# A change to a kernel

A Trainium2 kernel in Tile. Each change is traced through the code before it is run; then its result is given, and at the end why.

## The inputs

From the reference program:

~~~python
D_MODEL = 1024
BATCH = 1
SEQ = 128
DEPTH = 2
DEC_BATCH = 1
DEC_SEQ = 512
PAST_LEN = 128
GRID_W = 64
N_MIXERS = 2
N_MLA = (DEPTH + 1) // 2
N_FOURIER = DEPTH // 2
N_HEADS = 8
QK_NOPE = 128
QK_ROPE = 64
V_DIM = 128
Q_LORA = 512
KV_LORA = 256
AXIS_FREQS = QK_ROPE // 4
ROPE_THETA = 10000.0
N_FGROUPS = 4
FGROUP_DIM = D_MODEL // N_FGROUPS
D_FF = 2816
N_MOD = 9
Q_BLOCK = 128
EPS = 1e-6
ATTN_SCALE = 1.0 / math.sqrt(QK_NOPE + QK_ROPE)
kernel_name = "mla_fnet_macaron_dit_step"
_drawn_inputs = setup_inputs
def setup_inputs(seed: int = 0) -> dict:
    key = jax.random.key(seed)
    ks = jax.random.split(key, 24)
    f32 = jnp.float32
    D = D_MODEL
    nrm = lambda k, shape, s: (jax.random.normal(k, shape, f32) * s)
    return {
        "x_prompt": nrm(ks[0], (BATCH, SEQ, D), 1.0),
        "x_sample": nrm(ks[1], (DEC_BATCH, DEC_SEQ, D), 1.0),
        "cache_ckv": nrm(ks[2], (DEC_BATCH, N_MLA, PAST_LEN, KV_LORA), 1.0),
        "cache_kpe": nrm(ks[3], (DEC_BATCH, N_MLA, PAST_LEN, QK_ROPE), 1.0),
        "c": nrm(ks[4], (DEC_BATCH, D), 1.0),
        "c_ctx": nrm(ks[5], (D,), 1.0),
        "w_mod": nrm(ks[6], (DEPTH, D, N_MOD * D), 0.5 * D ** -0.5),
        "b_mod": nrm(ks[7], (DEPTH, N_MOD * D), 0.01),
        "norm_g": 1.0 + nrm(ks[8], (DEPTH, 3, D), 0.05),
        "ffn_wg": nrm(ks[9], (DEPTH, 2, D, D_FF), D ** -0.5),
        "ffn_wu": nrm(ks[10], (DEPTH, 2, D, D_FF), D ** -0.5),
        "ffn_wd": nrm(ks[11], (DEPTH, 2, D_FF, D), D_FF ** -0.5),
        "mla_w_dq": nrm(ks[12], (N_MLA, D, Q_LORA), D ** -0.5),
        "mla_q_norm": 1.0 + nrm(ks[13], (N_MLA, Q_LORA), 0.05),
        "mla_w_uq": nrm(ks[14], (N_MLA, Q_LORA, N_HEADS * (QK_NOPE + QK_ROPE)), Q_LORA ** -0.5),
        "mla_w_dkv": nrm(ks[15], (N_MLA, D, KV_LORA + QK_ROPE), D ** -0.5),
        "mla_kv_norm": 1.0 + nrm(ks[16], (N_MLA, KV_LORA), 0.05),
        "mla_w_ukv": nrm(ks[17], (N_MLA, KV_LORA, N_HEADS * (QK_NOPE + V_DIM)), KV_LORA ** -0.5),
        "mla_w_o": nrm(ks[18], (N_MLA, N_HEADS * V_DIM, D), (N_HEADS * V_DIM) ** -0.5),
        "fourier_w": nrm(ks[19], (N_FOURIER, D, D), D ** -0.5),
        "fourier_b": nrm(ks[20], (N_FOURIER, D), 0.01),
        "final_norm": 1.0 + nrm(ks[21], (D,), 0.05),
    }
def setup_inputs(seed=0):
    import zlib
    import numpy as np
    out = dict(_drawn_inputs(seed))
    spreads = {}
    factors = {'cache_ckv': 6.644, 'cache_kpe': 8.0, 'b_mod': 3.95, 'mla_q_norm': 8.0, 'fourier_b': 8.0}
    for name, (base, spread) in spreads.items():
        noise = np.random.default_rng([zlib.crc32(name.encode()), seed]).standard_normal(out[name].shape)
        drawn = base * np.exp(spread * noise) if base else spread * noise
        out[name] = __import__('jax').numpy.asarray(drawn.astype(out[name].dtype))
    for name, factor in factors.items():
        out[name] = (out[name] * factor).astype(out[name].dtype)
    return out
~~~

## The kernel

This version passes the check below. Parts that the changes do not touch are left out, as marked.

~~~python
import math
from functools import partial
from contextlib import ExitStack
import numpy as np
import concourse.bass as bass
import concourse.tile as tile
from concourse import mybir
from concourse.masks import make_identity
from concourse._compat import with_exitstack
F32 = mybir.dt.float32
F32R = mybir.dt.float32r
I32 = mybir.dt.int32
# ... lines 13 to 17 left out
KT = D // P
# ... lines 19 to 21 left out
NA = 384
NB = NT - NA
# ... lines 24 to 32 left out
UNIT = 2048
RAW = 1024
# ... lines 35 to 46 left out
class Final:
    def __init__(self, k):
        self.k, self.acc, self.task, self.xg = k, [None, None], [None, None], [[], []]
    def feed(self, d, H):
        k = self.k
        x = k.xs(d, H)
        if d < KT - 1:
            self.acc[H] = k.add_square(self.acc[H], x, H)
        else:
            self.acc[H] = [self.acc[H], k.add_square(None, x, H)]
        t = k.half(H, F32)
        k.nc.scalar.activation(t, x, AF.Copy, scale=k.cst[:, C_FN + d : C_FN + d + 1])
        self.xg[H].append(t)
    def finish(self, H):
        self.task[H] = self.k.spawn(self.k.final(self.xg[H], self.acc[H], H))
class Units:
    def __init__(self, k):
        self.k = k
# ... lines 65 to 120 stand in the diff
            return (yield from self.load_sums(ap, cols, eng))
        nc = self.k.nc
        hi = self.k.wpool.tile([P, UNIT], F32R, tag="whi", name=self.k.name("whi"))
        lo = self.k.wpool.tile([P, UNIT], F32R, tag="wlo", name=self.k.name("wlo"))
        raws = []
        for c in range(0, cols, RAW):
            e = min(RAW, cols - c)
            raw = self.k.raw()
            nc.sync.dma_start(raw[:, :e], ap[:, c : c + e])
            raws.append((raw, c, e))
        for i, (raw, c, e) in enumerate(raws):
            yield 1500 if i else 4000
            nc.scalar.copy(hi[:, c : c + e], raw[:, :e])
            for o in range(0, e, 512):
                w = min(512, e - o)
                eng.tensor_tensor(
                    lo[:, c + o : c + o + w],
                    raw[:, o : o + w],
                    hi[:, c + o : c + o + w].bitcast(F32),
                    op=ALU.subtract,
                )
        return hi, lo
    def get(self):
        if not self.ready:
            self.prefetch()
        return self.ready.pop(0).join()
class Task:
    def __init__(self, k, gen):
# ... lines 149 to 154 left out
    def join(self):
        while not self.done:
# ... lines 157 to 160 left out
class Norm:
    def __init__(self, k, l, i):
# ... lines 163 to 170 left out
        self.pauses = [(6000, 5000), (8000, 6000)]
# ... lines 172 to 181 left out
    def scale(self, d, H):
        k, nc = self.k, self.k.nc
        sc = k.mod[self.l][3 * self.i + 1]
        x = k.xs(d, H)
        hi, lo = (k.tah(), k.tah()) if H == 0 else (k.tbh(), k.tbh())
        for cols, c in k.parts(H):
            s = sc[:, d, c : c + 1]
            nc.scalar.activation(hi[:, cols], x[:, cols], AF.Copy, scale=s)
            k.mark = nc.vector.scalar_tensor_tensor(
                lo[:, cols], x[:, cols], s, hi[:, cols].bitcast(F32), ALU.mult, ALU.subtract
            )
        self.h[H][d] = (hi, lo)
    def extend(self, d):
        nc = self.k.nc
        sh = self.k.mod[self.l][3 * self.i][:, d, :]
        cols = slice(NA, NX) if self.carrier == 0 else slice(NB, NY)
        hi, lo = self.h[self.carrier][d]
        nc.scalar.copy(hi[:, cols], sh)
        nc.gpsimd.tensor_tensor(lo[:, cols], sh, hi[:, cols].bitcast(F32), op=ALU.subtract)
    def square(self, d, H):
        self.acc[H] = self.k.add_square(self.acc[H], self.k.xs(d, H), H, self.adder)
    def finish(self, H):
        self.task[H] = self.k.spawn(self.k.rstd(self.acc[H], H, D, not self.columns, *self.pauses[H]))
    def later(self, H, pace=500):
        self.feeds[H] = self.k.spawn(self.feed_all(H, pace))
    def feed_all(self, H, pace):
        for d in range(KT):
            yield pace
            self.feed(d, H)
        self.finish(H)
    def get(self, H):
        if self.feeds[H] is not None:
            self.feeds[H].join()
        return self.h[H]
    def r(self, H):
        self.get(H)
        return self.task[H].join()
class PreNorm:
    def __init__(self, k, l, i):
        self.k, self.l, self.i = k, l, i
        self.h = []
        self.acc = [None, None]
        self.task = [None, None]
# ... lines 225 to 231 stand in the diff
            self.started = True
            k.need_mod((self.l, 3 * self.i), (self.l, 3 * self.i + 1))
        sq = k.add_square(None if d == KT - 1 else self.acc[H], k.xs(d, H), H)
        self.acc[H] = [self.acc[H], sq] if d == KT - 1 else sq
    def finish(self, H):
        self.task[H] = self.k.spawn(self.normalise(H))
    def later(self, H, pace=300):
        self.feeds[H] = self.k.spawn(self.feed_all(H, pace))
    def feed_all(self, H, pace):
        for d in range(KT):
            yield pace
            self.feed(d, H)
        self.finish(H)
    def start(self):
        self.open = True
    def normalise(self, H):
        k, nc = self.k, self.k.nc
        r = yield from k.rstd(self.acc[H], H, D, True, *self.pauses[H], False, k.bank2)
# ... lines 250 to 272 stand in the diff
            self.feeds[H].join()
        self.task[H].join()
        return [tuple(t[:, self.k.cols(H)] for t in h) for h in self.h]
    def sums(self):
        k, nc = self.k, self.k.nc
        self.get(1)
        self.forms = {n: [None] * 4 for n in ("B11", "B21", "B22", "T1", "T2", "T3", "T4")}
        first, second = slice(0, NH), slice(NH, NT)
        tt = lambda o, a, b, op: nc.vector.tensor_tensor(o, a, b, op=op)
        def whole(pair):
            hi, lo = pair
            t = k.ta(F32)[:, :NH]
            tt(t, hi.bitcast(F32), lo.bitcast(F32), ALU.add)
            return t
        def keep(name, j, t, pair=None):
            hi, lo = pair or (k.wide(k.tpool, "sum", w=NH) for _ in range(2))
            nc.scalar.copy(hi, t)
            tt(lo, t, hi.bitcast(F32), ALU.subtract)
            self.forms[name][j] = (hi, lo)
        part = lambda i, cols: tuple(t[:, cols] for t in self.h[i])
        for j in range(4):
            for name, i, cols in (("B11", j, first), ("B21", 4 + j, first), ("B22", 4 + j, second)):
                self.forms[name][j] = part(i, cols)
            t1 = whole(self.forms["B11"][j])
            b12 = whole(part(j, second))
            yield 1500
            tt(t1, b12, t1, ALU.subtract)
            keep("T1", j, t1)
            yield 1500
            b22 = whole(self.forms["B22"][j])
            tt(b12, b22, b12, ALU.subtract)
            keep("T3", j, b12)
            yield 1500
            tt(t1, b22, t1, ALU.subtract)
            keep("T2", j, t1)
            yield 1500
        while not self.free:
            yield 500
        for j in range(4):
            b21 = whole(self.forms["B21"][j])
            t2 = whole(self.forms["T2"][j])
            tt(b21, b21, t2, ALU.subtract)
            keep("T4", j, b21, part(j, second))
            yield 2000
class Kern:
# ... lines 318 to 327 left out
        self.rpool = ent(tc.tile_pool(name="rpool", bufs=3))
        self.wpool = ent(tc.tile_pool(name="wpool", bufs=3))
# ... lines 330 to 336 left out
    def name(self, s):
        self.n += 1
        return f"{s}_{self.n}"
    def raw(self):
        return self.rpool.tile([P, RAW], F32, tag="raw", name=self.name("raw"))
# ... lines 342 to 349 left out
    def half(self, H, dt=F32R):
# ... lines 351 to 357 left out
    def const(self, shape, name, dt=F32):
        return self.cpool.tile(shape, dt, tag=name, name=name)
    def open_pool(self, name, bufs, side="left"):
        guard = self.tc.tile_pool(name=self.name(name), bufs=bufs, side=side, reuse_waits="tile")
        self.stack.setdefault(side, []).append(guard)
        return guard.__enter__()
    def close_pools(self, n, side="left"):
        for _ in range(n):
            self.stack[side].pop().__exit__(None, None, None)
    def open_phase(self, name):
        return self.open_pool(name, 1, "right")
    def close_phase(self):
        self.close_pools(1, "right")
    def open_halves(self, na, nb, side="left"):
        self.apool = self.open_pool("apool", na, side)
        self.bpool = self.open_pool("bpool", nb, side)
    def open_last(self):
# ... lines 375 to 381 stand in the diff
        return pool.tile([P, w], dt, tag=tag, name=self.name(tag))
    @staticmethod
    def cols(H):
        if isinstance(H, str):
            return slice(0, NH) if H == "first" else slice(NH, NT)
        return slice(0, NA) if H == 0 else slice(NA, NT)
    def spawn(self, gen):
        t = Task(self, gen)
        self.tasks.append(t)
        t.step()
        return t
    def tick(self, ns):
        self.now += ns
        for t in list(self.tasks):
            while not t.done and t.wake <= self.now:
# ... lines 397 to 399 left out
    def mm3(self, out, terms, n, first=True, last=True, skip=False):
        mm = partial(self.nc.tensor.matmul, skip_group_check=skip)
        end = len(terms) - 1
        for i, ((wh, wl), (xh, xl)) in enumerate(terms):
# ... lines 404 to 408 left out
        self.last = 3 * n / 2.35
    def split(self, src, hi, lo, eng=None):
        self.nc.scalar.copy(hi, src)
        i = (eng or self.nc.vector).tensor_tensor(lo, src, hi.bitcast(F32), op=ALU.subtract)
        if eng is None:
# ... lines 414 to 416 left out
    def add_square(self, acc, src, H, eng=None):
        sq = self.half(H, F32)
        self.nc.scalar.activation(sq, src, AF.Square)
        if acc is None:
            return sq
        i = (eng or self.nc.gpsimd).tensor_tensor(acc, acc, sq, op=ALU.add)
        if eng is None:
            self.pmark = i
        return acc
    def rstd(self, acc, H, dim, bcast=True, lag=6000, gap=4200, copy=True, bank=None):
# ... lines 427 to 432 left out
        for j in range(nb):
            for i, a in enumerate(accs):
# ... lines 435 to 442 left out
        nc.vector.tensor_scalar(v, st[:, :nb], 1.0 / dim, EPS, ALU.mult, ALU.add)
# ... lines 444 to 449 left out
        for j in range(nb):
            dg = self.spool.tile([P, P], F32, tag="dg", name=self.name("dg"), bufs=3)
            nc.vector.tensor_scalar(dg, self.ident, y[:, j : j + 1], None, ALU.mult)
            dgs.append(dg)
        yield min(gap, 1500)
        ps = (bank or self.bank)()
        for j in range(nb):
            nc.tensor.matmul(ps[:, j * P : (j + 1) * P], self.ones, dgs[j], start=True, stop=True)
        if bank is not None:
            return ps
        if not copy:
            return ps[:, :n]
        r = self.half(H, F32)
        nc.scalar.copy(r, ps[:, :n])
        return r
    def xs(self, d, H):
        if isinstance(H, str):
            return self.x[d][:, self.cols(H)]
        return self.x[d][:, 0:NA] if H == 0 else self.x[d][:, NA:NT]
    def parts(self, H):
        if H == "first":
            return [(slice(0, NH), 0)]
        if H == "second":
            return [(slice(0, NS - NH), 0), (slice(NS - NH, NH), 1)]
        return [(slice(0, NA), 0)] if H == 0 else [(slice(0, P), 0), (slice(P, NB), 1)]
    def mod_finish(self, l, m, ds=slice(0, KT)):
# ... lines 476 to 479 left out
        for c in range(2):
            nc.vector.tensor_tensor(t[:, ds, c], t[:, ds, c], b, op=ALU.add)
            if m % 3 == 1:
                o = C_NG + (l * 3 + m // 3) * KT
                g = self.cst[:, o + ds.start : o + ds.stop]
                nc.vector.scalar_tensor_tensor(t[:, ds, c], t[:, ds, c], 1.0, g, ALU.add, ALU.mult)
        if m % 3 == 2 and m != 5:
            nc.vector.tensor_scalar(t, t, 0.5, None, ALU.mult)
        if (l, m) == (1, 5):
            fb = self.cst[:, C_FB : C_FB + KT]
            for c in range(2):
                nc.vector.tensor_tensor(self.cfb[:, :, c], t[:, :, c], fb, op=ALU.mult)
    def mods(self, paces):
        nc = self.nc
        while self.modpre or self.modq:
# ... lines 495 to 500 left out
            (l, m, d), raw = self.modpre.pop(0)
            self.mod_load()
            for c in range(2):
                yield paces[l, m]
                with self.tc.issue_after(self.mark.ins):
                    nc.vector.tensor_tensor_reduce(
                        self.junk,
                        raw,
# ... lines 509 to 511 left out
                        ALU.mult,
                        ALU.add,
                        self.mod[l][m][:, d, c : c + 1],
                    )
            if d == KT - 1:
                self.mod_finish(l, m)
                self.mod_ready.add((l, m))
    def mod_load(self):
        if not self.modq or self.modstop:
            return
        l, m, d = self.modq.pop(0)
        raw = self.wmt[self.modn % 2]
        self.modn += 1
        self.nc.sync.dma_start(raw, self.io["wm"][l, m * KT + d])
        self.modpre.append(((l, m, d), raw))
# ... lines 527 to 531 left out
    def mods_stop(self):
        self.modstop = True
        self.modidle = False
        while not (self.modtask.done or self.modidle):
# ... lines 536 to 538 left out
    def need_mod(self, *lms):
        if all(lm in self.mod_ready for lm in lms):
            return
        stopped, self.modstop = self.modstop, False
        for lm in lms:
            while lm not in self.mod_ready:
# ... lines 545 to 548 left out
        ps = self.bank()
        for i in range(n):
            self.nc.tensor.matmul(ps[:, :P], self.ones, self.ones, start=True, stop=True)
    def mod_steps(self, m, d0, nd, tiles, pace):
# ... lines 553 to 555 left out
        ps = self.bank()
        k = 0
        for t, nk in tiles:
            yield pace
# ... lines 560 to 571 left out
        nc.scalar.copy(row[:, :w], ps[:, :w])
# ... lines 573 to 580 left out
        self.mod_finish(0, m, slice(d0, d0 + nd))
    def add_x(self, ps, d, H, gate, nxt=None):
        for cols, c in self.parts(H):
            xd = self.xs(d, H)[:, cols]
            self.mark = self.nc.vector.scalar_tensor_tensor(
                xd, ps[:, cols], gate[:, d, c : c + 1], xd, ALU.mult, ALU.add
            )
        if nxt is not None:
            nxt.feed(d, H)
    def products(self, ps, w, nrm, H, order):
# ... lines 591 to 593 left out
        for i, (k, m) in enumerate(order):
            s = slice((m * KT + k) * P, (m * KT + k + 1) * P)
# ... lines 596 to 603 left out
            if i < len(order) - 1:
                self.tick(self.last)
    def scaled(self, ps, nrm, H):
        nc = self.nc
        n = NA if H == 0 else NB
        r = nrm.r(H)
        bias = None
        if H == nrm.carrier:
            bias = self.spool.tile([P, 2, 2], F32, tag="gub", name=self.name("gub"), bufs=6)
            nc.scalar.copy(bias, ps.rearrange("p (m n) -> p m n", n=512)[:, :, n : n + 2])
        gu = []
        for m in range(2):
            t = self.half(H, F32)
            nc.vector.tensor_tensor(t, ps[:, m * 512 : m * 512 + n], r, op=ALU.mult)
            gu.append(t)
        return gu, bias
    def gated(self, gu, bias, H):
        nc = self.nc
        g, up = gu
        for cols, c in self.parts(H):
            nc.scalar.activation(g[:, cols], g[:, cols], AF.Silu, bias=bias[:, 0, c : c + 1])
            nc.vector.scalar_tensor_tensor(
                g[:, cols], up[:, cols], bias[:, 1, c : c + 1], g[:, cols], ALU.add, ALU.mult
            )
        hi, lo = self.half(H), self.half(H)
        self.split(g, hi, lo)
        return hi, lo
    def gate_up(self, w, nrm, H):
        ps = self.bank2()
        self.products(ps, w, nrm, H, [(k, m) for k in range(KT) for m in range(2)])
        gu, bias = self.scaled(ps, nrm, H)
# ... lines 635 to 654 left out
    def down(self, wds, gs, H, gate, nxt=None):
        n = NH if isinstance(H, str) else (NA if H == 0 else NB)
        for d in range(KT):
            ps = self.bank()[:, :n]
            terms = []
            for f in range(len(gs)):
                wh, wl = wds[f // 2]
                s = slice((f % 2) * D + d * P, (f % 2) * D + (d + 1) * P)
                terms.append(((wh[:, s], wl[:, s]), gs[f]))
            self.mm3(ps, terms, n)
            self.add_x(ps, d, H, gate, nxt)
            self.tick(self.last)
        if nxt is not None:
            nxt.finish(H)
    def ffn(self, l, i, nrm, nxt, begin=None):
        gm = (l, 2 if i == 0 else 8)
        gate = self.mod[l][gm[1]]
        u = self.units
        for ch, nf in enumerate(CHUNKS):
            last = ch == len(CHUNKS) - 1
            gA, gB = [], []
            if begin is not None and ch == 0:
                begin(nrm, gA, gB)
            for q in range(len(gA), nf, 2):
                if last and q == nf - 2:
                    self.mods_stop()
                ws = [u.get() for _ in range(min(2, nf - q))]
                self.gate_up_all(ws, nrm, gA, gB, u.prefetch)
            wds = [u.get() for _ in range(nf // 2)]
            self.need_mod(gm)
            self.down(wds, gA, 0, gate, nxt if last else None)
            self.down(wds, gB, 1, gate, nxt if last else None)
            u.prefetch(nf // 2)
    def gate_up_n(self, w, h, H, G):
        nc = self.nc
        n = NA if H == 0 else NB
        ps = self.bank2()
        wh, wl = w
        for k in range(KT):
            for m in range(2):
                s = slice((m * KT + k) * P, (m * KT + k + 1) * P)
# ... lines 696 to 700 left out
        nc.vector.tensor_tensor(g, ps[:, 512 : 512 + n], g, op=ALU.mult)
        self.split(g, *(t[:, self.cols(H)] for t in G))
        self.tick(self.last)
    def seven(self, w, forms, G):
        nc = self.nc
        tt = nc.vector.tensor_tensor
# ... lines 707 to 709 left out
        def product(out, wn, xn, first):
            wh, wl = w[wn]
            terms = []
            for j in range(4):
                s = slice(j * P, (j + 1) * P)
                terms.append(((wh[:, s], wl[:, s]), forms[xn][j]))
            self.mm3(out, terms, NH, first, skip=not first)
        def snap():
            t = temp()
            nc.scalar.copy(t, a)
            return t
        def finish(up, gate, H):
            tt(gate, up, gate, op=ALU.mult)
            self.split(gate, *(t[:, self.cols(H)] for t in G))
        product(a, "A11", "B11", True)
        s1 = snap()
        self.tick(self.last)
        yield
        product(c, "A12", "B21", True)
        tt(s1, c, s1, op=ALU.add)
        nc.scalar.activation(s1, s1, AF.Silu)
        self.tick(self.last)
        yield
        product(a, "S2", "T2", False)
# ... lines 734 to 736 left out
        product(b, "S3", "T3", True)
        self.tick(self.last)
        yield
        product(a, "S1", "T1", False)
        s3 = snap()
        tt(s3, b, s3, op=ALU.add)
        self.tick(self.last)
        yield
        product(a, "S4", "B22", False)
        gate2 = temp()
        nc.scalar.activation(gate2, a, AF.Silu)
        finish(s3, gate2, "second")
        self.tick(self.last)
        yield
        product(b, "A22", "T4", False)
# ... lines 752 to 757 stand in the diff
        u = self.units
        wide = lambda n: [tuple(self.wide(self.gpool, "g") for _ in range(2)) for _ in range(n)]
        for ch, nf in enumerate(CHUNKS):
            last = ch == len(CHUNKS) - 1
            if ch == 0:
                gs = []
                for q in range(0, nf, 2):
                    ws = [u.get() for _ in range(2)]
                    new = wide(2)
                    for w, G in zip(ws, new):
                        self.gate_up_n(w, nrm.get(0), 0, G)
                    for j, (w, G) in enumerate(zip(ws, new)):
                        self.gate_up_n(w, nrm.get(1), 1, G)
                        u.prefetch()
                        if q == j == 0:
# ... lines 773 to 778 stand in the diff
                    if old is None:
                        new = self.seven(u.get(), nrm.forms, G)
                        for _ in range(5):
                            next(new)
                    else:
                        new = self.seven(u.get(), nrm.forms, G)
                        for step in (new, new, old, new, old, new, new):
                            next(step, None)
                            if step is old and old.gi_frame is None:
                                u.live -= 1
                                u.prefetch()
                    old = new
                for _ in range(2):
                    next(old, None)
                u.live -= 1
                u.prefetch()
            nrm.free = True
# ... lines 796 to 806 stand in the diff
        wh, wl = w
        ps = self.bank()[:, :n]
        nk = len(h)
        terms = []
        for k in range(nk):
            s = slice(base + (mt * nk + k) * P, base + (mt * nk + k + 1) * P)
            hi, lo = h[k]
            terms.append(((wh[:, s], wl[:, s]), (hi[:, :n], lo[:, :n])))
        self.mm3(ps, terms, n)
        return ps
    def project_norm(self, w, nrm, H, mt, biases, key):
        ps = self.project(w, 0, nrm.get(H), H, mt, True)
        if H == 0:
            b = self.spool.tile([P, 2], F32, tag="pb", name=self.name("pb"), bufs=8)
            self.nc.scalar.copy(b, ps[:, NA:NX])
            biases[key] = b
        t = self.half(H, F32)
        self.nc.vector.tensor_tensor(t, ps[:, : NA if H == 0 else NB], nrm.r(H), op=ALU.mult)
        return t, biases[key]
    def rope(self, ps, H, bias=None):
# ... lines 827 to 829 left out
        if bias is None:
            nc.scalar.copy(q, ps)
        else:
            for cols, c in self.parts(H):
# ... lines 834 to 837 left out
        nc.vector.tensor_tensor(a, q, cos, op=ALU.mult)
        nc.vector.tensor_tensor(sw, sw, sin, op=ALU.mult)
        r = self.half(H, F32)
        nc.vector.tensor_tensor(r, a, sw, op=ALU.add)
        return r
    def mla(self, nrm, nxt):
# ... lines 844 to 846 left out
        gate = self.mod[0][5]
        W = (NA, NB)
# ... lines 849 to 851 left out
        self.rtab = [[rt[:, o : o + W[H]] for o in (H * NA, NT + H * NA)] for H in range(2)]
# ... lines 853 to 860 left out
        for H in range(2):
            acc = None
            for mt in range(4):
# ... lines 864 to 866 left out
                for cols, c in self.parts(H):
                    nc.vector.tensor_scalar(t[:, cols], t[:, cols], b[:, c : c + 1], None, ALU.add)
                acc = self.add_square(acc, t, H)
                nc.scalar.activation(hi, t, AF.Copy, scale=g)
                nc.vector.scalar_tensor_tensor(lo, t, g, hi.bitcast(F32), ALU.mult, ALU.subtract)
                cq[H][mt] = (hi, lo)
                self.tick(self.last)
                if H == 1 and mt % 2 == 1:
                    u.prefetch()
            tcq[H] = self.spawn(self.rstd(acc, H, 512, False))
        wkv = u.get()
        ckv = [((self.ta(), self.ta()), (self.ta(), self.ta())) for _ in range(2)]
        kp = [
            tuple(pool.tile([P, NA], F32R, name=f"kp{i}{H}", tag=f"kp{i}{H}") for H in range(2)) for i in range(2)
        ]
        def kv_finish(raws, acc, H):
            r = yield from self.rstd(acc, H, 256, True, 4500, 6500)
            for kt, t in enumerate(raws):
                g = self.cst[:, C_KN + kt : C_KN + kt + 1]
                nc.vector.scalar_tensor_tensor(t, t, g, r, ALU.mult, ALU.mult)
                self.split(t, ckv[kt][0][H][:, : W[H]], ckv[kt][1][H][:, : W[H]])
# ... lines 888 to 891 left out
        for H in range(2):
            raws, acc = [], None
            for mt in range(2):
                t, b = self.project_norm(wkv, nrm, H, mt, bias, ("k", mt))
                for cols, c in self.parts(H):
                    nc.vector.tensor_scalar(t[:, cols], t[:, cols], b[:, c : c + 1], None, ALU.add)
                acc = self.add_square(acc, t, H)
                raws.append(t)
                self.tick(self.last)
            tkv[H] = self.spawn(kv_finish(raws, acc, H))
        u.prefetch()
        wpe = u.get()
        for H in range(2):
            t, b = self.project_norm(wpe, nrm, H, 0, bias, "pe")
            r = self.rope(t, H, b)
            self.split(r, kp[0][H][:, : W[H]], kp[1][H][:, : W[H]])
# ... lines 908 to 910 left out
        u.prefetch()
# ... lines 912 to 918 left out
        def rope_q(wu, H, S):
            ps = self.project(wu, 1024, cq[H], H, 0)
            r = self.rope(ps, H)
            for hd in range(2):
                s = self.half(H)
                o, q = 64 * hd, 64 - 64 * hd
                nc.scalar.copy(s[o : o + 64, :], r[o : o + 64, :])
                self.mark = nc.vector.tensor_tensor(
                    s[q : q + 64, :], r[o : o + 64, :], s[o : o + 64, :].bitcast(F32), op=ALU.subtract
# ... lines 928 to 939 left out
        def k_nope(wu, hd):
            kk = []
            for H in range(2):
# ... lines 943 to 945 left out
                for kt in range(2):
                    s = slice(1536 + (hd * 2 + kt) * P, 1536 + (hd * 2 + kt + 1) * P)
# ... lines 948 to 954 left out
        def values(wv):
            v = []
            for t in range(6):
# ... lines 958 to 960 left out
                for kt in range(2):
                    s = slice(kt * 256, (kt + 1) * 256)
# ... lines 963 to 969 left out
                else:
                    vp = self.tb(F32)
                    nc.scalar.copy(vp, ps)
# ... lines 973 to 975 left out
        def qcols(qt):
            return (0, slice(qt * P, (qt + 1) * P)) if qt < 3 else (1, slice((qt - 3) * P, (qt - 2) * P))
        def softmax(sp, ncols, sc):
# ... lines 979 to 981 left out
            nc.vector.scalar_tensor_tensor(nm, mx, -1.0, sc, ALU.mult, ALU.mult)
            p = self.ppool.tile([P, NT], F32, tag="p", name=self.name("p"))[:, :ncols]
            sm = self.small(1)
            nc.scalar.activation(p, sp, AF.Exp, bias=nm, scale=sc, accum_out=sm)
            rs = self.small(1)
            nc.vector.reciprocal(rs, sm)
            nc.vector.tensor_scalar(p, p, rs, None, ALU.mult)
            return p
        qscale = [None, None]
        def scores(st, hd, qt):
# ... lines 992 to 1016 left out
            if qscale[H] is None:
                qscale[H] = pool.tile([P, 4], F32, name=f"qscale{H}", tag=f"qscale{H}")
                y = tcq[H].join()
                nc.vector.tensor_scalar(qscale[H][:, : W[H] // P], y, SCALE, None, ALU.mult)
            j = c.start // P
            sc = qscale[H][:, j : j + 1]
            p = softmax(sp[:, 128:768], NT, sc) if qt < 4 else softmax(sp[:, 0:P], P, sc)
# ... lines 1024 to 1040 left out
        def weighted(st, hd, qp, pt, ot):
            ps = self.bank()[:, :256]
            cs = slice(hd * P, (hd + 1) * P)
# ... lines 1044 to 1050 left out
        def prompt_t(p):
# ... lines 1052 to 1054 left out
            nc.scalar.copy(pt[:, 0:P], ps[:, 0:P])
# ... lines 1056 to 1061 left out
        def oproj(ot, wo, H, nxt=None):
            for d in range(KT):
                ps = self.bank()[:, : W[H]]
                terms = []
                for hd in range(2):
                    s = slice(hd * D + d * P, hd * D + (d + 1) * P)
                    terms.append(((wo[0][:, s], wo[1][:, s]), ot[hd][H]))
                self.mm3(ps, terms, W[H])
                self.add_x(ps, d, H, gate, nxt if H == 0 else None)
                self.tick(self.last)
                yield
            if nxt is not None:
                if H == 0:
                    nxt.finish(H)
                else:
                    nxt.later(H)
        fill = []
        def f(n):
            while n and fill:
# ... lines 1081 to 1083 left out
                except StopIteration:
                    fill.pop(0)
# ... lines 1086 to 1098 left out
        for pr in range(4):
            ot = [[(self.ta(), self.ta()), (self.tb(), self.tb())] for _ in range(2)]
# ... lines 1101 to 1110 left out
            elif begun:
# ... lines 1112 to 1128 left out
            else:
                k1 = k_nope(wu, 1)
                u.prefetch()
# ... lines 1132 to 1135 left out
            if pr > 0:
                wv = u.get()
                u.prefetch()
                st["v"] = values(wv)
            u.prefetch()
# ... lines 1141 to 1160 left out
            if pr > 0:
                u.prefetch()
            wo = u.get()
            fill += [oproj(ot, wo, H, nxt if pr == 3 else None) for H in range(2)]
        f(100)
        u.prefetch(2)
        self.close_phase()
    def fourier(self, nrm, nxt):
        nc = self.nc
        u = self.units
        gate = self.mod[1][5]
# ... lines 1172 to 1204 left out
        for t, g in [(t, g) for g in range(4) for t in range(3)] + [(t, g) for g in range(4) for t in (3, 4)]:
# ... lines 1206 to 1209 left out
            for k in range(2):
                hh, hl = nrm.get(H)[2 * g + k]
                s = slice(k * 256, (k + 1) * 256)
# ... lines 1213 to 1215 left out
            if t < 4:
                hi, lo = self.tb(), self.tb()
                nc.scalar.activation(hi, ps, AF.Copy, scale=y)
                self.mark = nc.vector.scalar_tensor_tensor(lo, ps, y, hi.bitcast(F32), ALU.mult, ALU.subtract)
# ... lines 1220 to 1228 left out
            while len(late) > (4 if (t, g) != (4, 3) else 0):
                nc.scalar.copy(*late.pop(0))
        u.prefetch()
# ... lines 1232 to 1236 left out
        def pq(g):
            pp = self.bank()
            self.mm3(pp[:, :NC], [(tuple(a[:, :P] for a in A1[t, g]), tab(ct, t, NC)) for t in range(4)], NC)
            self.tick(self.last)
            pq = self.bank()
            self.mm3(pq[:, :256], [(tuple(a[:, P:] for a in A1[t, g]), tab(st, t, 256)) for t in range(4)], 256)
# ... lines 1243 to 1251 left out
        nc.scalar.copy(rs[:, 0:257], pr[:, 0:257])
        nc.scalar.copy(rs[:, 257:512], pr[:, 1:256])
        nc.scalar.copy(rs[:, 512:640], pr[:, 384:512])
# ... lines 1255 to 1260 left out
        for g in range(4):
# ... lines 1262 to 1266 left out
            for s, op, inv in ((0, ALU.subtract, ALU.add), (1, ALU.add, ALU.subtract)):
# ... lines 1268 to 1274 left out
                if s == 1:
                    nc.scalar.copy(yt[0:1, :], rs[32 * g : 32 * g + 1, :])
                nc.vector.tensor_tensor(yt[:, 0:513:512], yt[:, 0:513:512], cb[s][:, g, :], op=ALU.add)
                hs2 = []
                for H in range(2):
                    hi, lo = self.half(H), self.half(H)
                    self.split(yt[:, :NA] if H == 0 else yt[:, NA:], hi, lo, None if H == 0 else nc.gpsimd)
                    hs2.append((hi, lo))
                y[2 * g + s] = hs2
        u.prefetch(2)
        def out(w, q, H):
            n = NA if H == 0 else NB
            for j in range(2):
                with self.tc.issue_after(self.mark.ins):
                    for cols, c in self.parts(H):
                        xd = self.xs(2 * q + j, H)[:, cols]
                        nc.vector.tensor_scalar(xd, xd, self.cfb[:, 2 * q + j, c : c + 1], None, ALU.add)
                ps = self.bank()[:, :n]
                terms = []
                for k in range(KT):
# ... lines 1295 to 1301 stand in the diff
        out(ws[0], 0, 1)
        u.prefetch()
        for q in range(1, 4):
            ws.append(u.get())
            out(ws[q], q, 0)
        nxt.finish(0)
# ... lines 1308 to 1314 stand in the diff
        if H == 0:
            r = yield from self.rstd(acc, H, D, True, 1300, 1600)
            for d in range(KT):
                nc.vector.tensor_tensor(xg[d], xg[d], r, op=ALU.mult)
                nc.sync.dma_start(self.io["o_y"][d][:, :NA], xg[d])
                yield 1000
            return
        r = yield from self.rstd(acc, H, D, True, 0, 0, False)
        outs = [self.raw().rearrange("p (d n) -> p d n", n=NB) for _ in range(2)]
        for d in range(KT):
            out = outs[d // 4]
            nc.vector.tensor_tensor(out[:, d % 4], xg[d], r, op=ALU.mult)
            if d % 2 == 1:
                o = self.io["o_y"][d - 1 : d + 1, :, NA:].rearrange("d p n -> p d n")
                nc.sync.dma_start(o, out[:, d % 4 - 1 : d % 4 + 1])
    def run(self):
# ... lines 1331 to 1333 left out
        for l in range(2):
            for i in range(2):
                if i == 1 and l == 0:
                    u.add(io["dq"][0])
                    u.add(io["dq"][1])
                    u.add(io["dkv"])
                    u.add(io["kpe"], 1024)
                    u.add(io["uq"][0])
                    u.add(io["uv"][0], 512)
                    for p in range(1, 4):
                        if p == 1:
                            u.add(io["uq"][p])
                        u.add(io["wo"][p - 1])
                        if p > 1:
                            u.add(io["uq"][p])
                        u.add(io["uv"][p], 512)
                    u.add(io["wo"][3])
                elif i == 1:
                    u.add(io["dft1"], 512)
                    u.add(io["dftc"], 4 * 258)
                    u.add(io["dfts"], 1024)
                    for q in range(4):
                        u.add(io["fw"][q])
                f = 0
                for nf in CHUNKS:
                    for j in range(f, f + nf):
                        u.add(io["gu"][l * 2 + i, j], "sums" if l == i == 1 and f else UNIT)
                    for j in range(f // 2, (f + nf) // 2):
                        u.add(io["dn"][l * 2 + i, j])
                    f += nf
# ... lines 1364 to 1375 left out
        self.mod = [[self.const([P, KT, 2], f"mod{l}_{m}") for m in range(NMOD)] for l in range(2)]
# ... lines 1377 to 1397 left out
        def begin(nrm, gA, gB):
            spare = [self.junk, *self.wmt, self.crow[:, :D], self.crow[:, D:]]
            def tiles(src, nk, o, ahead=4):
                n = src.shape[0]
                for q in range(min(ahead, n)):
                    nc.sync.dma_start(spare[(o + q) % 5], src[q])
                def gen():
                    for q in range(n):
                        yield spare[(o + q) % 5], nk
                        if q + ahead < n:
                            nc.sync.dma_start(spare[(o + q + ahead) % 5], src[q + ahead])
# ... lines 1409 to 1413 left out
            A, B = slice(0, NA), slice(NA, NT)
            t = tiles(io["wm1"][0], 2, 0)
            load_x(lower, A)
            u.prefetch(2, nc.vector)
# ... lines 1418 to 1430 left out
            step = self.spawn(self.mod_steps(1, 4, 4, t, 900))
            nrm.finish(0)
# ... lines 1433 to 1438 left out
            u.prefetch()
            first = []
            step = self.spawn(self.mod_steps(0, 0, KT, tiles(io["wm0"], 1, 3), 1200))
            for f in range(2):
                self.products(ps[f], ws[f], nrm, 0, [(k, m) for m in range(2) for k in upper])
                first.append(self.scaled(ps[f], nrm, 0))
# ... lines 1445 to 1448 left out
            nrm.finish(1)
# ... lines 1450 to 1457 left out
            self.gate_up_rest(ws, nrm, first, gA, gB, u.prefetch)
# ... lines 1459 to 1461 left out
        self.open_halves(40, 46)
        self.ppool = self.open_pool("ppool", 3)
# ... lines 1464 to 1471 left out
        nrm.pauses = [(2500, 1000), (12000, 6000)]
        nxt = Norm(self, 0, 1)
        self.ffn(0, 0, nrm, nxt, begin)
        mods_off()
        nrm, nxt = nxt, Norm(self, 0, 2)
        nxt.pauses[0] = (7500, 5500)
        self.mla(nrm, nxt)
        mods_on()
        mods_go()
        nrm, nxt = nxt, Norm(self, 1, 0)
        self.ffn(0, 1, nrm, nxt)
        nrm, nxt = nxt, Norm(self, 1, 1)
        nxt.columns = True
        nxt.pauses = [(6000, 0), (5000, 0)]
        self.mods_start()
        self.ffn(1, 0, nrm, nxt)
        self.modtask.join()
        mods_off()
        nrm, nxt = nxt, PreNorm(self, 1, 2)
        self.fourier(nrm, nxt)
        self.close_pools(len(self.stack["left"]))
        self.open_last()
        nxt.start()
        def to_halves():
            self.close_pools(2)
            self.open_halves(24, 24)
        nrm, nxt = nxt, Final(self)
        self.ffn_last(1, 1, nrm, nxt, to_halves)
        for t in nxt.task:
# ... lines 1501 to 1506 left out
_TPERM = np.concatenate([np.arange(0, 257), np.arange(511, 256, -1)])
def _tables():
    f8 = np.float64
    rows = np.repeat(np.arange(NS // 64, dtype=np.float32), 64)
    cols = np.tile(np.arange(64, dtype=np.float32), NS // 64)
# ... lines 1512 to 1516 left out
    for a in range(2):
        for h in range(2):
            r = slice(a * 32 + h * 16, a * 32 + h * 16 + 16)
# ... lines 1520 to 1540 left out
def _layout(inputs):
# ... lines 1542 to 1544 left out
    xs = i["x_sample"][0].T[:, _TPERM]
    a["x"] = np.concatenate([xs, i["x_prompt"][0].T], axis=1).reshape(KT, P, NT)
# ... lines 1547 to 1559 left out
    a["wm1"] = wm[0, :, D : 2 * D].reshape(KT // 2, 2, P, 2, 512).transpose(3, 0, 2, 1, 4).reshape(2, KT // 2, P, RAW)
    a["wm0"] = wm[0, :, :D].reshape(KT, P, RAW)
# ... lines 1562 to 1564 left out
    a["gu"] = np.stack([gu(i["ffn_wg"]), gu(i["ffn_wu"])], axis=3).reshape(4, NF, P, UNIT)
    a["dn"] = i["ffn_wd"].reshape(4, NF // 2, 2, P, D).transpose(0, 1, 3, 2, 4).reshape(4, NF // 2, P, UNIT)
# ... lines 1567 to 1569 left out
    a["dq"] = dq.reshape(P, 2, UNIT).transpose(1, 0, 2)
    wkv = i["mla_w_dkv"][0]
    a["dkv"] = kmaj(wkv[:, :256], 2).reshape(P, UNIT)
# ... lines 1573 to 1576 left out
    for p in range(4):
        hp = slice(2 * p, 2 * p + 2)
# ... lines 1579 to 1591 left out
    a["wo"] = i["mla_w_o"][0].reshape(4, 2, P, D).transpose(0, 2, 1, 3).reshape(4, P, UNIT)
# ... lines 1593 to 1602 left out
    a["fw"] = kmaj(fw, 8).reshape(P, 4, UNIT).transpose(1, 0, 2)
# ... lines 1604 to 1609 left out
def kernel(**inputs):
# ... lines 1611 to 1614 left out
    for name, v in _layout(inputs).items():
        arrays[f"in_{name}"] = v
        io[name] = nc.dram_tensor(f"in_{name}", v.shape, mybir.dt.from_np(v.dtype), kind="ExternalInput").ap()
    for name, shape in _OUTS.items():
        io[name] = nc.dram_tensor(f"out_{name}", shape, F32, kind="ExternalOutput").ap()
# ... lines 1620 to 1630 left out
~~~

## The check

Each version is built for the chip and then run in the instruction-level simulator with its race detector on. The run must end, and the outputs must be finite and agree with the reference within bounds. A version can fail by a data race, a semaphore race, a deadlock, NaN or inf, wrong values, a read of memory that it has not written, or a refusal by the build. The simulator fills memory that was never written with NaN and refuses most reads of bytes that still belong to an earlier tile. Tile gives a tile its slot at its first write; tiles of one tag take their slots in the order in which the code first writes them, while other ready work may be reordered; a deadlock over slots is found when the kernel is built.

## Change 1, to the kernel above

~~~diff
--- before.py
+++ after.py
@@ -65,56 +65,64 @@
         self.todo = []
         self.ready = []
         self.turn = self.served = self.live = 0
+        self.pace = 1900
+        self.eng = self.k.nc.gpsimd
     def add(self, ap, cols=UNIT):
         self.todo.append((ap, cols))
     def prefetch(self, n=1, eng=None):
         for _ in range(n):
             if self.todo:
-                self.ready.append(self.k.spawn(self.load(*self.todo.pop(0), eng or self.k.nc.gpsimd)))
+                self.ready.append(self.k.spawn(self.load(*self.todo.pop(0), eng or self.eng)))
     def load_sums(self, ap, cols, eng):
         k, nc = self.k, self.k.nc
         W = UNIT // 4
-        r1, r2 = k.raw(), k.raw()
+        turn = self.turn
+        self.turn += 1
+        r1 = k.raw()
+        r2 = k.wide(k.rawpool, "raw", F32, RAW) if turn % 2 else k.raw()
         nc.sync.dma_start(r1, ap[:, :RAW])
         nc.sync.dma_start(r2, ap[:, RAW:])
         hi = k.wpool.tile([P, UNIT], F32R, tag="whi", name=k.name("whi"))
         lo = k.wpool.tile([P, UNIT], F32R, tag="wlo", name=k.name("wlo"))
-        turn = self.turn
-        self.turn += 1
         forms = {}
-        def low(eng, lo, src, hi):
-            for o in range(0, src.shape[1], W):
-                c = slice(o, o + W)
-                eng.tensor_tensor(lo[:, c], src[:, c], hi[:, c].bitcast(F32), op=ALU.subtract)
-        def put(names, src, eng, at=None):
-            h, l = (k.wide(k.fpool, "form", w=W) for _ in range(2)) if at is None else (hi[:, at], lo[:, at])
-            nc.scalar.copy(h, src)
-            low(eng, l, src, h)
-            for n, name in enumerate(names):
-                forms[name] = tuple(t[:, n * W : (n + 1) * W] for t in (h, l))
-        yield 3500
+        tt = nc.vector.tensor_tensor
+        def high(name, src, at=None):
+            forms[name] = tuple(k.wide(k.fpool, "form", w=W) for _ in range(2)) if at is None else (hi[:, at], lo[:, at])
+            nc.scalar.copy(forms[name][0], src)
+        def low(name, src):
+            h, l = forms[name]
+            tt(l, src, h.bitcast(F32), op=ALU.subtract)
+        yield 4000
         while self.served < turn:
             yield 300
         s1 = k.wide(k.spool2, "s1", F32, W)
-        put(("A11", "A12"), r1, eng, slice(0, RAW))
-        yield 500
-        nc.vector.tensor_tensor(s1, r2[:, :W], r2[:, W:], op=ALU.add)
-        nc.vector.tensor_tensor(r2[:, :W], r1[:, :W], r2[:, :W], op=ALU.subtract)
-        yield 500
-        put(("S1",), s1, eng, slice(RAW, RAW + W))
-        nc.vector.tensor_tensor(s1, s1, r1[:, :W], op=ALU.subtract)
+        tt(s1, r2[:, :W], r2[:, W:], op=ALU.add)
+        high("A11A12", r1, slice(0, RAW))
+        yield self.pace
+        low("A11A12", r1)
+        high("S1", s1, slice(RAW, RAW + W))
+        high("A22", r2[:, W:], slice(RAW + W, UNIT))
+        yield self.pace
+        low("S1", s1)
+        tt(s1, s1, r1[:, :W], op=ALU.subtract)
+        tt(r2[:, :W], r1[:, :W], r2[:, :W], op=ALU.subtract)
+        yield self.pace
         while self.live > 1:
             yield 300
         self.live += 1
-        put(("S2",), s1, nc.vector)
-        nc.vector.tensor_tensor(r1[:, W:], r1[:, W:], s1, op=ALU.subtract)
-        yield 700
-        put(("S3",), r2[:, :W], nc.vector)
-        yield 700
-        put(("S4",), r1[:, W:], nc.vector)
-        yield 700
-        put(("A22",), r2[:, W:], eng, slice(RAW + W, UNIT))
+        tt(r1[:, W:], r1[:, W:], s1, op=ALU.subtract)
+        high("S2", s1)
+        high("S3", r2[:, :W])
+        yield self.pace
+        low("S2", s1)
+        low("S3", r2[:, :W])
+        high("S4", r1[:, W:])
+        yield self.pace
+        low("A22", r2[:, W:])
+        low("S4", r1[:, W:])
         self.served += 1
+        h, l = forms["A11A12"]
+        forms["A11"], forms["A12"] = (h[:, :W], l[:, :W]), (h[:, W:], l[:, W:])
         return forms
     def load(self, ap, cols, eng):
         if cols == "sums":
@@ -225,7 +233,7 @@
         self.feeds = [None, None]
         self.open = self.free = False
         self.started = False
-        self.pauses = [(2500, 3000), (9000, 3000)]
+        self.pauses = [(2500, 2000), (6000, 3000)]
     def feed(self, d, H):
         k = self.k
         if not self.started:
@@ -250,23 +258,29 @@
         n = NA if H == 0 else NB
         ts = [r[:, 512 : 512 + n], k.bank()[:, :n]]
         sh, sc = (k.mod[self.l][3 * self.i + j] for j in range(2))
+        def scaled(d):
+            for cols, c in k.parts(H):
+                nc.vector.scalar_tensor_tensor(
+                    ts[d % 2][:, cols], k.xs(d, H)[:, cols], sc[:, d, c : c + 1], r[:, cols], ALU.mult, ALU.mult
+                )
+        scaled(0)
+        yield 400
+        scaled(1)
+        while not self.open:
+            yield 200
         for d in range(KT):
-            while not self.open:
-                yield 200
             if not H:
                 self.h.append((k.wide(k.hpool, "h"), k.wide(k.hpool, "h")))
             hi, lo = (t[:, k.cols(H)] for t in self.h[d])
             t = ts[d % 2]
-            x = k.xs(d, H)
             for cols, c in k.parts(H):
                 b = sh[:, d, c : c + 1]
-                nc.vector.scalar_tensor_tensor(
-                    t[:, cols], x[:, cols], sc[:, d, c : c + 1], r[:, cols], ALU.mult, ALU.mult
-                )
                 nc.scalar.activation(hi[:, cols], t[:, cols], AF.Identity, bias=b)
                 k.mark = nc.vector.scalar_tensor_tensor(
                     lo[:, cols], t[:, cols], b, hi[:, cols].bitcast(F32), ALU.add, ALU.subtract
                 )
+            if d + 2 < KT:
+                scaled(d + 2)
             yield 900
     def get(self, H):
         if self.feeds[H] is not None:
@@ -375,7 +389,8 @@
         self.hpool = self.open_pool("hpool", 2 * KT)
         self.tpool = self.open_pool("tpool", 3 * KT)
         self.gpool = self.open_pool("gpool", 2 * max(CHUNKS), "right")
-        self.open_halves(8, 3, "right")
+        self.open_halves(7, 2, "right")
+        self.rawpool = self.open_pool("raws", 1, "right")
         self.spool2 = self.open_pool("sums", 2, "right")
         self.fpool = self.open_pool("forms", 12, "right")
     def wide(self, pool, tag, dt=F32R, w=NT):
@@ -752,6 +767,23 @@
         tt(s2, b, s2, op=ALU.add)
         finish(s2, s1, "first")
         self.tick(self.last)
+    def pin(self, start=False):
+        traced = self.nc.cur_bb.bb.instructions
+        if not start:
+            for i in traced[self.pinned :]:
+                if i.engine in self.order:
+                    prev = self.order[i.engine]
+                    if prev is not None:
+                        self.tc.add_manual_dep(
+                            i,
+                            prev.name,
+                            mybir.DependencyInfo(mybir.DependencyClass.NoSync, mybir.DependencyReason.DATA),
+                            reason="program order",
+                        )
+                    self.order[i.engine] = i
+        else:
+            self.order = {getattr(mybir.EngineType, e): None for e in ("PE", "DVE", "Activation")}
+        self.pinned = len(traced)
     def ffn_last(self, l, i, nrm, nxt, before_last):
         gm = (l, 2 if i == 0 else 8)
         gate = self.mod[l][gm[1]]
@@ -773,6 +805,9 @@
                             sums = self.spawn(nrm.sums())
                     gs += new
             else:
+                if ch == 1:
+                    u.eng = self.nc.vector
+                    self.pin(True)
                 gs = wide(nf)
                 old = None
                 for G in gs:
@@ -796,11 +831,15 @@
             wds = [u.get() for _ in range(nf // 2)]
             if last:
                 before_last()
+            if ch:
+                self.pin()
             for H in (0, 1) if ch == 0 or last else ("second", "first"):
                 g = [tuple(t[:, self.cols(H)] for t in G) for G in gs]
                 self.down(wds, g, H, gate, nxt if last else None)
             if ch == 0:
                 sums.join()
+            elif not last:
+                self.pin()
             u.prefetch(nf // 2)
     def project(self, w, base, h, H, mt, ext=False):
         n = NX if ext and H == 0 else (NA if H == 0 else NB)
@@ -1295,7 +1334,7 @@
                     s = slice((j * KT + k) * P, (j * KT + k + 1) * P)
                     terms.append(((w[0][:, s], w[1][:, s]), y[k][H]))
                 self.mm3(ps, terms, n)
-                self.add_x(ps, 2 * q + j, H, gate, nxt if H == 0 else None)
+                self.add_x(ps, 2 * q + j, H, gate, nxt)
                 self.tick(self.last)
         ws = [u.get()]
         out(ws[0], 0, 0)
@@ -1308,7 +1347,7 @@
         for q in range(1, 4):
             out(ws[q], q, 1)
             u.prefetch()
-        nxt.later(1)
+        nxt.finish(1)
         self.close_phase()
     def final(self, xg, acc, H):
         nc = self.nc
~~~

### Trace

1. The diff, hunk by hunk.
 - `Units`: adds `pace` and `eng`. `load_sums` is rewritten: odd turns take `r2` from a one-slot pool "raws", all low parts go to VectorE, and the forms come in a new order.
 - `PreNorm`: new pauses. In `normalise`, `scaled(0)` and `scaled(1)` write PSUM before `open`, and later ones run two steps ahead.
 - `open_last`: halves 8/3 become 7/2, and "raws" is added on the right.
 - `pin`: adds NoSync edges in traced order on PE, DVE and Activation. `ffn_last` calls it from chunk 1 on and sets `u.eng` to VectorE.
 - `fourier`: `out` feeds `nxt` for both halves, and `later(1)` becomes `finish(1)`.

2. Arithmetic of `load_sums`. W = 512, r1 = [A11|A12], r2 = [A21|A22].
 - `tt(s1, r2[:, :W], r2[:, W:], op=ALU.add)` gives S1, whose high goes to columns 1024..1535. A22's high goes to 1536..2047.
 - `low("S1", s1)` precedes `tt(s1, s1, r1[:, :W], op=ALU.subtract)`, which makes S2.
 - r2[:, :W] becomes A11-A21 = S3. A22 sits in r2[:, W:], untouched until its late low.
 - `low("A11A12", r1)` is traced before r1[:, W:] becomes S4 = A12-S2.
 - `forms["A11"], forms["A12"]` are cut from 1024 columns at 512. Every name used by `seven` (A11, A12, A22, S1 to S4) is written. The formulas match the removed ones.

3. Operands. Each new VectorE operation has fp32 SBUF inputs starting at partition 0, so the Trainium skill's quadrant hang (VectorE: DVE Perf Modes) does not arise. The `scaled` writes to PSUM are 4-byte, with one PSUM input at most per instruction: for `r` and `t`, `r` is the only PSUM input and `t` the output. In the low step `t` is the only PSUM input.

4. Do raw slots close a cycle under pinned order? `rpool` has 3 slots.
 - Turn 0 takes two, turn 1 takes one plus "raws", and turn 2 takes two again, freed by turn 0. `while self.served < turn` keeps the reads in turn order.
 - Turn 3's `r2` waits for turn 1's "raws" slot, whose last reader is turn 1's `low("A22", ...)`, traced earlier.
 - The worst place is the end of a chunk. The last sums load can be held at `while self.live > 1` with S4 and A22's late low still to come while a `dn` load is spawned. That last unit has about 300 + 2*1900 ns to go, against the `dn` load's 4000, so either may be traced first.
 - Sums units per chunk come in pairs (`nf // 2` is used), so the last turn is odd and holds one `rpool` slot. `dn` takes two, making 3 in all. No DMA waits on a reader pinned behind its own consumer.

5. Forms: S2, S3 and S4 use 6 tiles per unit, and 12 slots hold two units. `live` admits a third only after `u.live -= 1`, when all products of the old unit have been traced. Their PE order is earlier, so the wait is met. `s1` has two slots and `served` keeps one unit in that stretch.

6. Are 7 A halves enough? The `seven` temporaries: after five steps s1, s2 and s3 are held (the s2 snap lies in lines left out). In (new, new, old, new, old, new, new) a new s1 makes 4 and the old gate2 makes 5. `finish` frees two, the new s2 makes 4, and the old's end frees two. The peak is 5. In chunk 0 `sums` holds t1, b12 and b22, and `gate_up_n` a temporary. H = 1 needs B temporaries one after another, for which two slots suffice. The last chunk opens 24/24 before its `down` products.

7. `pin`. An edge goes from each instruction to the previous one traced on the same engine, so the edges follow trace order and cannot form a cycle by themselves. Slots were shown to be freed by earlier trace entries. `pinned` is advanced on every call, and `pin(True)` creates `order` before the first use. NoSync edges remove none of Tile's semaphores.

8. PSUM in `normalise`. `ts[1]` now takes its bank at `scaled(1)`, before `open`, and holds it through the remaining `out` calls.
 - Those tiles need one bank at a time, and nothing they need waits on the held bank.
 - Release follows in the loop after `nxt.start()`.
 - `scaled(d + 2)` writes `ts[d % 2]` after both readers of step d are traced, so Tile orders it. No element of `ts` is read before its write: d = 0 and 1 are written by the first two calls, d = 7 by d = 5.
 - `h` is still touched only after `open`, once `hpool` exists.

9. Feeding of H = 1. `out(ws[0], 0, 1)` feeds d = 0 and 1, and the later loop feeds 2 to 7. At d = 7 `acc` becomes the two-element list, as `rstd` gets for H = 0. `feeds[1]` stays None and `get` tests for that.

10. Does H = 1's `acc` outlive its pool? The squares now come from `half(1)` while the fourier halves are open. `finish(1)` spawns `normalise`, whose lag is 6000. No tick stands between that and `close_pools(len(self.stack["left"]))`. If `rstd` yields `lag` before its matmuls (lines left out), these reads are traced after the pool's exit.
 - Pools opened by `open_pool` carry `reuse_waits="tile"`, and a tile's release depends on all its accessors. A new tile over those bytes then waits for the late matmul.
 - That matmul needs only the squares and a bank, neither of which waits on the new tile, so no cycle appears.
 - Whether the builder counts an access traced after the exit is not in the printed lines, so this remains a real risk.

11. Space: one A and one B half go (about 2.5 KiB) and 4 KiB comes. Growth is near 1.5 KiB, and the total cannot be formed.

12. Weighing. Arithmetic, slots, pins and PSUM all close. The riskiest new access is the late read of H = 1's squares, closed by `reuse_waits="tile"` if late accessors count; otherwise a refused read (G) or a race would come first. The forecast is a pass with that reservation.

Verdict before the run: it passes the check (chance of passing: 66 in 100).

### Result

The version deadlocked.

~~~text
DeadlockException: Deadlock detected!
Tile raw_3118_21417 (needed by I-21419, InstDMACopy from kernel.py::84) is waiting for a slot of tag 'raw' of pool 'raws_2910' (bufs=1); all of that tag's slots are held by raw_3055_20905.
Tile raw_3096_21216 (needed by I-21217, InstDMACopy from kernel.py::137) is waiting for a slot of tag 'raw' of pool 'rpool' (bufs=3); all of that tag's slots are held by raw_3054_20904, raw_3079_21077, raw_3080_21079.
Tile whi_3077_21075 (needed by I-21133, InstTensorCopy from kernel.py::141) is waiting for a slot of tag 'whi' of pool 'wpool' (bufs=3); all of that tag's slots are held by whi_3011_20593, whi_3052_20902, whi_3056_20908.
If the tiles on a line above must be live at the same time, raise bufs= for their tag or give some of them another tag.
  line 1659, in kernel: with tile.TileContext(nc) as tc:
~~~

## Trying a fix

The message names three `whi` holders in `wpool` (bufs=3): whi_3011, whi_3052 and whi_3056. whi_3077 is needed by I-21133, the plain load's `nc.scalar.copy` at line 141. That load holds raw_3079 and raw_3080, so raw_3096 waits; raw_3118 waits for raw_3055. Loads run further ahead than three units and only `yield 4000` paces the copy, so it is likely traced before the unit three places earlier has had its last product. `self.pin()` now fixes PE and Activation order: that last product stands on PE behind a product of the next unit, and the `snap` copy which that product needs stands behind I-21133. A repair can trace each unit's first write after unit n-3's last reader. `load_sums` needs the same gate, since a sums unit can follow `dn` units still in use. A fourth buffer would cost 16 KiB.

~~~diff
--- before.py
+++ after.py
@@ -67,4 +67,6 @@
         self.turn = self.served = self.live = 0
         self.pace = 1900
+        self.seq = 0
+        self.used = math.inf
         self.eng = self.k.nc.gpsimd
     def add(self, ap, cols=UNIT):
@@ -78,4 +80,5 @@
         W = UNIT // 4
         turn = self.turn
+        n = self.seq
         self.turn += 1
         r1 = k.raw()
@@ -94,5 +97,5 @@
             tt(l, src, h.bitcast(F32), op=ALU.subtract)
         yield 4000
-        while self.served < turn:
+        while self.served < turn or n > self.used + 3:
             yield 300
         s1 = k.wide(k.spool2, "s1", F32, W)
@@ -126,4 +129,6 @@
         return forms
     def load(self, ap, cols, eng):
+        self.seq += 1
+        n = self.seq
         if cols == "sums":
             return (yield from self.load_sums(ap, cols, eng))
@@ -139,4 +144,6 @@
         for i, (raw, c, e) in enumerate(raws):
             yield 1500 if i else 4000
+            while n > self.used + 3:
+                yield 300
             nc.scalar.copy(hi[:, c : c + e], raw[:, :e])
             for o in range(0, e, 512):
@@ -808,4 +815,5 @@
                 if ch == 1:
                     u.eng = self.nc.vector
+                    u.used = u.seq - len(u.ready)
                     self.pin(True)
                 gs = wide(nf)
@@ -822,4 +830,5 @@
                             if step is old and old.gi_frame is None:
                                 u.live -= 1
+                                u.used += 1
                                 u.prefetch()
                     old = new
@@ -827,4 +836,5 @@
                     next(old, None)
                 u.live -= 1
+                u.used += 1
                 u.prefetch()
             nrm.free = True
@@ -841,4 +851,5 @@
             elif not last:
                 self.pin()
+            u.used += nf // 2
             u.prefetch(nf // 2)
     def project(self, w, base, h, H, mt, ext=False):
~~~

From chunk 1 on, at most three units lie between the last one used up and the one being written, so no pinned copy waits for a later reader. Each `get` comes once unit n-3 is used up, so its join can end. Raw tiles then peak at one from a sums unit plus two of a `dn` load, if pacing holds. No space is added. A second fault, such as the late squares of step 10 or a hidden order over halves, remains possible. Chance of passing: 66 in 100.

The patched version passed the check.

The run confirms that holding the first writes of `hi` and `lo` back until unit n-3 is used up ends the deadlock, and that the late squares and halves pass; it was not run on a chip. It does not test the gate in `load_sums` apart from the one in `load`. The bound stated before the run counts the unit being written: `n` is at most `used + 3`, so at most two units lie between. That each join can end also rests on `CHUNKS`, in lines left out: the `nf // 2` gets of `wds` need `nf // 2` to be at most three from chunk 1 on. The fault is cured with `pin` kept. Given up is the tracing of `hi` and `lo` splits further ahead than three units; the DMAs still run ahead.

## Why change 1 failed

Two rules decide it: the NoSync edges of `pin`, which are in the code, and that a tile takes its slot at its first write, which the check states, and keeps it until all its accessors are done. Before the change, no such edge bound a plain load's early copy, so ready Activation work traced after it could overtake it and release the slot.

On a chip. The build stops while the instructions are being ordered, so no program exists and nothing reaches a chip.

The trace in hindsight. Step 4 reached the right place and closed it wrongly. It saw that a sums load can be held at `while self.live > 1` and that "either may be traced first", then counted only raw slots: "No DMA waits on a reader pinned behind its own consumer." Its three `rpool` raws agree with the message, but the plain load's `hi` and `lo` in `wpool`, `bufs=3`, were never counted. Two live units and the gated one already make three; the plain load is the fourth.

The time estimate of "300 + 2*1900 ns" also ignored that the `live` gate has no fixed length: it ends only when `ffn_last` has run a unit's `seven` to its end and executes `u.live -= 1`.

Step 7 repeated the error: "Slots were shown to be freed by earlier trace entries" was argued for raws, forms and `s1`, never for `whi`. Edges that form no cycle alone can close one with a slot wait. In step 12's "Arithmetic, slots, pins and PSUM all close", the slots and pins fall with steps 4 and 7. Step 10's pool-exit worry did not appear in the message, and the patched version keeps those lines and passes.

To carry over. When a change pins engine order to trace order, check every tag, weight tiles as well as staging tiles. No first write may wait for a slot whose last reader is itself held, directly or through what it needs, behind that first write or behind work that needs it. Tracing a pinned first write after that last reader is a simple way to ensure this. A first write on a queue that is not pinned, such as a load's DMA, may be traced earlier if no pinned work that needs it stands ahead of that reader or of what the reader needs. Check ungated load paths against gated ones.
